# A change to a kernel

A Trainium2 kernel in raw Bass. Each change is traced through the code before it is run; then its result is given, and at the end why.

## The inputs

From the reference program:

~~~python
D_MODEL = 1024
BATCH = 1
SEQ = 512
DEPTH = 1
DEC_BATCH = 1
DEC_SEQ = 32
PAST_LEN = 512
CHUNK = 64
HEAD_DIM = 64
N_HEADS = D_MODEL // HEAD_DIM
N_KV_HEADS = 4
GROUP = N_HEADS // N_KV_HEADS
WINDOW = 128
N_BUCKETS = 32
MAX_DISTANCE = 128
CONV_WIDTH = 3
D_CONV = D_MODEL
N_GROUPS = 8
EXPERTS_PER_GROUP = 8
N_EXPERTS = N_GROUPS * EXPERTS_PER_GROUP
TOP_K_IN_GROUP = 2
D_EXPERT = 512
EXPERT_BLOCK = 128
RMS_EPS = 1e-6
Q_COLS = N_HEADS * HEAD_DIM
KV_COLS = N_KV_HEADS * HEAD_DIM
COL_SIZES = (Q_COLS, KV_COLS, KV_COLS, D_CONV, D_CONV, D_CONV, D_MODEL, D_MODEL)
SPLIT_POINTS = tuple(int(v) for v in np.cumsum(COL_SIZES)[:-1])
IN_COLS = sum(COL_SIZES)
kernel_name = "hybrid_swa_shortconv_hiermoe_stream_step"
_drawn_inputs = setup_inputs
def setup_inputs(seed: int = 0) -> dict:
    key = jax.random.key(seed)
    ks = jax.random.split(key, 26)
    f32 = jnp.float32
    L = DEPTH
    rows = min(WINDOW, PAST_LEN)
    def nrm(k, shape, scale):
        return jax.random.normal(k, shape, f32) * scale
    return {
        "x_prompt": nrm(ks[0], (BATCH, SEQ, D_MODEL), 1.0),
        "x_sample": nrm(ks[1], (DEC_BATCH, DEC_SEQ, D_MODEL), 1.0),
        "state_attn_k": nrm(ks[2], (L, DEC_BATCH, rows, N_KV_HEADS, HEAD_DIM), 1.0),
        "state_attn_v": nrm(ks[3], (L, DEC_BATCH, rows, N_KV_HEADS, HEAD_DIM), 1.0),
        "state_conv": nrm(ks[4], (L, DEC_BATCH, CONV_WIDTH - 1, D_CONV), 1.0),
        "c_prompt": nrm(ks[5], (BATCH, D_MODEL), 1.0),
        "c_sample": nrm(ks[6], (DEC_BATCH, D_MODEL), 1.0),
        "rel_bias": nrm(ks[7], (N_BUCKETS, N_HEADS), 0.5),
        "w_ada": nrm(ks[8], (L, D_MODEL, 6 * D_MODEL), D_MODEL ** -0.5),
        "b_ada": nrm(ks[9], (L, 6 * D_MODEL), 0.02),
        "norm1_w": 1.0 + nrm(ks[10], (L, D_MODEL), 0.05),
        "w_in": nrm(ks[11], (L, D_MODEL, IN_COLS), D_MODEL ** -0.5),
        "q_norm_w": 1.0 + nrm(ks[12], (L, HEAD_DIM), 0.05),
        "k_norm_w": 1.0 + nrm(ks[13], (L, HEAD_DIM), 0.05),
        "attn_sinks": nrm(ks[14], (L, N_HEADS), 1.0),
        "conv_w": nrm(ks[15], (L, CONV_WIDTH, D_CONV), CONV_WIDTH ** -0.5),
        "w_out": nrm(ks[16], (L, D_MODEL, D_MODEL), D_MODEL ** -0.5),
        "norm2_w": 1.0 + nrm(ks[17], (L, D_MODEL), 0.05),
        "w_router_group": nrm(ks[18], (L, D_MODEL, N_GROUPS), D_MODEL ** -0.5),
        "b_router_group": nrm(ks[19], (L, N_GROUPS), 0.01),
        "w_router_expert": nrm(ks[20], (L, N_GROUPS, D_MODEL, EXPERTS_PER_GROUP), D_MODEL ** -0.5),
        "b_router_expert": nrm(ks[21], (L, N_GROUPS, EXPERTS_PER_GROUP), 0.01),
        "w_gate": nrm(ks[22], (L, N_EXPERTS, D_MODEL, D_EXPERT), D_MODEL ** -0.5),
        "w_up": nrm(ks[23], (L, N_EXPERTS, D_MODEL, D_EXPERT), D_MODEL ** -0.5),
        "w_down": nrm(ks[24], (L, N_EXPERTS, D_EXPERT, D_MODEL), D_EXPERT ** -0.5),
    }
def setup_inputs(seed=0):
    import zlib
    import numpy as np
    out = dict(_drawn_inputs(seed))
    spreads = {}
    factors = {'q_norm_w': 8.0, 'attn_sinks': 15.204, 'b_router_group': 8.0, 'b_router_expert': 5.416}
    for name, (base, spread) in spreads.items():
        noise = np.random.default_rng([zlib.crc32(name.encode()), seed]).standard_normal(out[name].shape)
        drawn = base * np.exp(spread * noise) if base else spread * noise
        out[name] = jnp.asarray(drawn.astype(out[name].dtype))
    for name, factor in factors.items():
        out[name] = (out[name] * factor).astype(out[name].dtype)
    return out
~~~

## The kernel

This version passes the check below. Parts that the changes do not touch are left out, as marked.

~~~python
from contextlib import ExitStack
import concourse.bass as bass
from concourse import mybir
F32 = mybir.dt.float32
F32R = mybir.dt.float32r
BF16 = mybir.dt.bfloat16
F16 = mybir.dt.float16
U32 = mybir.dt.uint32
I32 = mybir.dt.int32
ALU = mybir.AluOpType
ACT = mybir.ActivationFunctionType
AX = mybir.AxisListType
P = 128
D = 1024
KT8 = D // P
SEQ = 512
DEC = 32
WIN = 128
HD = 64
# ... lines 20 to 23 left out
NE = NG * EPG
DE = 512
EPS = 1e-6
PAD = 2
NT = PAD + SEQ + PAD + DEC
HALF = NT // 2
SAMP = PAD + SEQ + PAD
TILES = [(PAD + P * t, P, 0) for t in range(SEQ // P)] + [(SAMP, DEC, 1)]
NTT = len(TILES)
NTOK = SEQ + DEC
# ... lines 34 to 40 left out
NSING = NE // 2
NDOUB = 17
NBLK = NSING + NDOUB
NBODY = NSING // 2
OOB = 2048.0
HOLE = 41
NLEAD = 4
ONE_EACH, TWO_EACH = 3, 10
ORDER = (0, 1, 4, 2, 3)
O_EXP, O_SING, O_DOUB = 0, NE + NDOUB, NE + NDOUB + NSING + 1
O_SUM = O_DOUB + NDOUB + 1
O_N = O_SUM + 2
R_N1, R_CW, R_ST, R_QN, R_KN, R_C, R_ALL = 0, 8, 32, 48, 49, 50, 66
class Chain:
# ... lines 55 to 60 left out
    def enter(self, i, per, first=0):
        self.start, self.per = self.base + self.n - first * per, per
        self.base, self.n = self.start + i * per, 0
# ... lines 64 to 66 left out
def encoder_step(nc, ins, outs):
    g = ins
    y_p, y_s, nk_p, nv_p, ncv_p, nk_s, nv_s, ncv_s = outs
    with ExitStack() as ctx:
# ... lines 71 to 88 left out
        yc_dram = nc.dram_tensor("yc_dram", [2 * NTOK, D], F32).ap()
# ... lines 90 to 95 left out
        ident = sb("ident", [P, P])
# ... lines 97 to 111 left out
        oinfo = sb("oinfo", [1, O_N], I32)
# ... lines 113 to 134 left out
        qraw, q2, rq, _, sga, sgc, tmpA, cbuf, cu, cv, tB = named
# ... lines 136 to 161 left out
        x1 = region(0, NTT * D).rearrange("p (t n) -> p t n", t=NTT)
# ... lines 163 to 240 left out
        xg = [region(o, D), region(o + D, D)]
        xT = [region(o + 2 * D, D).rearrange("p (k n) -> p k n", k=KT8), kvcur[:, 0:D].rearrange("p (k n) -> p k n", k=KT8)]
        yb = [region(o + 3 * D, D), region(o + 4 * D, D)]
# ... lines 244 to 246 left out
        y_home = [wdoub[t // 2][:, 2 * D * (t % 2):2 * D * (t % 2) + 2 * D] for t in range(NTT)]
# ... lines 248 to 256 left out
        ps = ctx.enter_context(nc.psum_tensor("ps", [P, 8, 512], F32))
# ... lines 258 to 295 left out
        const_rdy, zero_rdy = sem("const_rdy"), sem("zero_rdy")
# ... lines 297 to 314 left out
        route_cst, M_rdy, cum_mm, dest_rdy = (sem(n) for n in ("route_cst", "M_rdy", "cum_mm", "dest_rdy"))
        slot_mm, table_rdy, oinfo_rdy = sem("slot_mm"), sem("table_rdy"), sem("oinfo_rdy")
        slot_used = [sem(f"slot_used{i}") for i in range(6)]
        doub_ld, doub_used = ([sem(f"doub_{n}{i}") for i in range(3)] for n in ("ld", "used"))
        list_rdy, flag_rdy = sem("list_rdy"), sem("flag_rdy")
# ... lines 320 to 323 left out
        fin_rdy, zero_st, sums_rdy, hot_rdy, last_mm = (sem(n) for n in ("fin_rdy", "zero_st", "sums_rdy", "hot_rdy", "last_mm"))
# ... lines 325 to 341 left out
        def window(t):
# ... lines 343 to 346 left out
            return SEQ, 0, WIN + DEC
        def token_cols(t):
            c0, rows, _ = TILES[t]
# ... lines 350 to 356 left out
        def _(sp):
            for t in range(NTT):
                sp.dma_start(xt[t][0:TILES[t][1], :], x_rows[t]).then_inc(tile_ld[t], 16)
# ... lines 360 to 362 left out
                    sp.dma_start(wv, w_in[:, :, C_V:C_V + 256]).then_inc(wv_ld, 16)
            sp.dma_start(wk, w_in[:, :, C_K:C_K + 256]).then_inc(wk_ld, 16)
            for i in range(6):
# ... lines 366 to 373 stand in the diff
            for a in range(2):
                sp.wait_ge(kn_rdy, a + 1)
                for h in range(2):
                    sp.dma_start(kTd[HD * (1 - h):HD * (1 - h) + HD, 2 * a + h, :],
                                 kTd[HD * h:HD * h + HD, 2 * a + h, :]).then_inc(kdup_st, 16)
# ... lines 379 to 387 stand in the diff
                    sp.dma_start(wi[i], w_in[:, :, bass.ds(WI_COL[i] + P + P * j, P)]).then_inc(wi_ld[i], 16)
                    if i == 2:
                        sp.wait_ge(ada_mm, j + 5)
                        sp.dma_start(wstage[0], w_ada[:, :, bass.ds(5 * 512 + 512 * j, 512)]).then_inc(ada_ld[0], 16)
# ... lines 392 to 396 left out
            sp.dma_start(g1bc[:, 0, :], bass.AP(mod_dram, 2 * D, [[0, P], [1, D]])).then_inc(g1_ld, 16)
# ... lines 398 to 403 left out
            for q in range(4):
                sp.dma_start(xq[32 * q:32 * q + 32, :], g["x_sample"][0, :, 256 * q:256 * q + 256]).then_inc(mods_ld, 16)
                sp.dma_start(g1q[32 * q:32 * q + 32, :], bass.AP(mod_dram, 8 * D + 256 * q, [[0, 32], [1, 256]])).then_inc(mods_ld, 16)
            for dst, part in ((a2bc, 4), (b2bc, 3)):
                sp.dma_start(dst[0:DEC, 1, :], bass.AP(mod_dram, (6 + part) * D, [[0, DEC], [1, D]])).then_inc(mods_ld, 16)
            for s in range(2):
# ... lines 410 to 415 stand in the diff
            sp.wait_ge(mix_mm, NTT)
            for s in (1, 3, 4):
                sp.dma_start(ws[:, s, :], mats[s // 2][FIRST + s % 2]).then_inc(slot_ld[s], 16)
            sp.dma_start(wdoub[0], mats[0][0]).then_inc(doub_ld[0], 16)
            sp.wait_ge(rt_mm, NTT)
            sp.wait_ge(xg_ld[0], 16)
# ... lines 422 to 424 left out
            def expert(item):
                return sp.value_load(oinfo[0:1, bass.ds(item + O_EXP, 1)], min_val=0, max_val=NE - 1)
            def flag(at, most=1):
                return sp.value_load(oinfo[0:1, bass.ds(at, 1)], min_val=0, max_val=most)
            def load_single(blk):
                of = [expert(2 * blk + e) for e in range(2)]
                chunks = flag(blk + O_SING, 2)
                def half_loads(halves):
                    for s in range(6):
                        if s % 2 in halves:
                            sp.wait_ge(slot_used[s], blk)
                            sp.dma_start(ws[:, s, :], mats[s // 2][bass.ds(of[s % 2], 1)].rearrange("e p n -> p (e n)")).then_inc(slot_ld[s], 16)
                        else:
                            sp.sem_inc(slot_ld[s], 16)
                with sp.If(chunks > 1):
                    half_loads((0, 1))
                with sp.If(chunks < 2):
                    with sp.If(chunks > 0):
                        half_loads((0,))
            def load_double(k):
                of = expert(k + NE)
                for s in range(3):
                    sp.wait_ge(doub_used[s], k + 1)
                    sp.dma_start(wdoub[s], mats[s][bass.ds(of, 1)].rearrange("e p n -> p (e n)")).then_inc(doub_ld[s], 16)
            with sp.Fori(0, NLEAD + 1) as i:
                load_single(2 * i + 1)
                load_single(2 * i + 2)
            def body(k, doubles):
                load_single(2 * k + (2 * NLEAD + 1))
                for d in doubles:
                    more = flag(d + O_DOUB)
                    with sp.If(more > 0):
                        load_double(d)
                load_single(2 * k + (2 * NLEAD + 2))
            with sp.Fori(1, ONE_EACH) as k:
                body(k, (k,))
            with sp.Fori(ONE_EACH, TWO_EACH) as k:
# ... lines 462 to 464 left out
            sp.wait_ge(list_rdy, 3)
            blocks = sp.value_load(oinfo[0:1, O_SUM:O_SUM + 1], min_val=1, max_val=NSING)
            pairs = sp.value_load(oinfo[0:1, O_SUM + 1:O_SUM + 2], min_val=16, max_val=16 * NDOUB)
            sp.wait_ge(y_free[0], blocks)
            sp.wait_ge(y_st[1], pairs)
            for t, (_, rows, _) in enumerate(TILES):
                sp.dma_start(y_home[t][0:rows, :],
                             yc_dram[2 * P * t:2 * P * t + 2 * rows, :].rearrange("(p c) n -> p (c n)", c=2)).then_inc(tile_ld[t], 16)
            for t, (_, rows, _) in enumerate(TILES):
                sp.wait_ge(fin_rdy, t + 1)
                sp.dma_start(y_rows[t], y_home[t][0:rows, 0:D]).then_inc(out_st, 16)
# ... lines 476 to 478 left out
        def _(pool):
            ch = Chain(pool, pool_ch)
            pool.memset(ident[:], 0.0).then_inc(const_rdy, 1)
            pool.memset(ones[:], 1.0).then_inc(const_rdy, 1)
            pool.memset(bones[:], 0.0).then_inc(const_rdy, 1)
            pool.wait_ge(const_rdy, 3)
            pool.affine_select(out=ident[:], in_=ident[:], compare_op=ALU.not_equal, fill=1.0, base=0,
                               pattern=[[-1, P]], channel_multiplier=1).then_inc(const_rdy, 1)
            pool.affine_select(out=upper[:], in_=ones[:], compare_op=ALU.is_gt, fill=0.0, base=0,
                               pattern=[[1, P]], channel_multiplier=-1).then_inc(const_rdy, 1)
            for h in range(2):
                pool.wait_ge(const_rdy, 5 + h)
                pool.memset(bones[HD * h:HD * h + HD, HD * h:HD * h + HD], 1.0).then_inc(const_rdy, 1)
            pool.wait_ge(const_rdy, 7)
# ... lines 493 to 506 left out
            pool.dma_start(sink, bass.AP(g["attn_sinks"].tensor, 0, [[0, P], [1, NH]])).then_inc(misc_ld, 16)
# ... lines 508 to 548 left out
            pool.tensor_copy(vcur[:, :, :], vT[:, :, 0:HD]).then_inc(kcur_rdy, 1)
# ... lines 550 to 553 left out
            pool.dma_start(rb72[:, 0:NG], bass.AP(g["b_router_group"].tensor, 0, [[0, P], [1, NG]])).then_inc(router_ld, 16)
            pool.dma_start(rb72[:, NG:72], bass.AP(g["b_router_expert"].tensor, 0, [[0, P], [1, NE]])).then_inc(router_ld, 16)
            with pool.Fori(0, NJ - 1) as j:
# ... lines 557 to 568 left out
                pool.tensor_copy(vcur[:, :, :], vT[:, :, bass.ds(HD * kv, HD)]).then_inc(kcur_rdy, 1)
# ... lines 570 to 574 left out
            pool.memset(kvcur[:, :], 0.0).then_inc(route_cst, 1)
            pool.wait_ge(route_cst, 1)
            pool.iota(iota64, [[1, NE]], base=0, channel_multiplier=0, allow_small_or_imprecise_dtypes=True).then_inc(route_cst, 1)
            pool.memset(wts[:, :, :, :], 0.0).then_inc(route_cst, 1)
            pool.iota(iota128, [[1, P]], base=0, channel_multiplier=0, allow_small_or_imprecise_dtypes=True).then_inc(route_cst, 1)
            pool.iota(icol, [[0, 1]], base=0, channel_multiplier=1, allow_small_or_imprecise_dtypes=True).then_inc(route_cst, 1)
            pool.iota(bedges, [[1, NBLK]], base=0, channel_multiplier=0, allow_small_or_imprecise_dtypes=True).then_inc(route_cst, 1)
            pool.iota(tokc, [[P, NTT]], base=-1024, channel_multiplier=1, allow_small_or_imprecise_dtypes=True).then_inc(route_cst, 1)
            pool.iota(qoff, [[CAP, 2]], base=1, channel_multiplier=0, allow_small_or_imprecise_dtypes=True).then_inc(route_cst, 1)
            pool.wait_ge(h2_rdy, 3)
            pool.memset(xg[0], 0.0).then_inc(route_cst, 1)
            pool.memset(onesrow, 1.0).then_inc(route_cst, 1)
            pool.wait_ge(mix_mm, NTT)
            pool.iota(val, [[2 * P, NTT], [1, 2]], base=-int(OOB), channel_multiplier=2,
                      allow_small_or_imprecise_dtypes=True).then_inc(route_cst, 1)
# ... lines 590 to 592 left out
            pool.dma_start(h2_dram[P * ORDER[-1] + HD:P * ORDER[-1] + P, :], h2b[HD:P, (NTT - 1) % 2, :]).then_inc(h2_half_st, 16)
            chs = (ch, Chain(pool, pool_ch2))
            def gather(col, c):
                chs[c](pool.tensor_copy(cur[:, c:c + 1], toki[:, col]))
                hold(nc.gpsimd)
                pool.indirect_dma_start(
                    out=xg[c], out_offset=None, in_=h2_dram,
                    in_offset=bass.IndirectOffsetOnAxis(ap=cur[:, c:c + 1], axis=0),
                    bounds_check=NTOK - 1, oob_is_err=False).then_inc(xg_ld[c], 16)
            def weights_of(k, c, first, at):
                chs[c](pool.tensor_copy(cur[:, at:at + 1], dsti[:, bass.ds(k + first, 1)]))
                hold(nc.gpsimd)
                pool.indirect_dma_start(
                    out=wsl[:, 2 * c:2 * c + 2], out_offset=None, in_=w_dram,
                    in_offset=bass.IndirectOffsetOnAxis(ap=cur[:, at:at + 1], axis=0),
                    bounds_check=2 * NTOK - 1, oob_is_err=False).then_inc(wsl_ld[c], 16)
            def next_rows(k, c, first):
# ... lines 610 to 613 left out
                gather(bass.ds(k + (first + ahead), 1), c)
            def scatter(k, c, at):
                pool.wait_ge(y_dve[c], k + 1)
                hold(nc.gpsimd)
                pool.indirect_dma_start(
                    out=yc_dram, out_offset=bass.IndirectOffsetOnAxis(ap=cur[:, at:at + 1], axis=0),
                    in_=yb[c], in_offset=None,
                    bounds_check=2 * NTOK - 1, oob_is_err=False).then_inc(y_st[c], 16)
            def single(k, u, before=True):
                if before:
                    scatter(k - 1, 0, (4, 2)[u])
                weights_of(k, 0, 0, (2, 4)[u])
                if before:
                    pool.wait_ge(y_st[0], 16 * k)
                    hold(nc.gpsimd).then_inc(y_free[0], 1)
                next_rows(k, 0, 0)
            def double(k, before=True):
                if before:
                    pool.wait_ge(y_st[1], 16 * k)
                    hold(nc.gpsimd).then_inc(y_free[1], 1)
                weights_of(k, 1, NSING, 3)
                next_rows(k, 1, NSING)
                scatter(k, 1, 3)
# ... lines 637 to 642 stand in the diff
            pool.indirect_dma_start(
                out=xg[0], out_offset=None, in_=h2_dram,
                in_offset=bass.IndirectOffsetOnAxis(ap=cur[:, 0:1], axis=0),
                bounds_check=NTOK - 1, oob_is_err=False).then_inc(xg_ld[0], 16)
            pool.wait_ge(list_rdy, 1)
            total = ends_s[0:1, NE - 1:NE]
            singles, doubles = obuf[0:1, O_SING:O_SING + NSING], obuf[0:1, O_DOUB:O_DOUB + NDOUB]
            pool.memset(obuf[0:1, O_SING:O_SUM], 0.0).then_inc(flag_rdy, 1)
# ... lines 651 to 660 left out
            pool.tensor_copy(oinfo[0:1, O_SING:O_SUM], obuf[0:1, O_SING:O_SUM]).then_inc(oinfo_rdy, 1)
            pool.wait_ge(mxT_mm[0], 1)
            pool.wait_ge(xg_ld[0], 16)
            pool.wait_ge(table_rdy, 3)
            gather(slice(1, 2), 0)
            ch(pool.memset(xg[1], 0.0))
# ... lines 667 to 686 stand in the diff
                singles_at(k, NLEAD)
                doubles_at(k)
            for c in range(2):
                chs[c].leave(ONE_EACH)
            with pool.Fori(ONE_EACH, TWO_EACH) as k:
                chs[0].enter(k, 4, ONE_EACH)
                chs[1].enter(k, 4, ONE_EACH)
                singles_at(k, NLEAD)
                doubles_at(2 * k - ONE_EACH)
# ... lines 696 to 706 stand in the diff
            pool.wait_ge(hot_rdy, 2)
            pool.tensor_scalar(last_hot, token_iota, last_tok, None, ALU.is_equal).then_inc(hot_rdy, 1)
            for t, (_, rows, _) in enumerate(TILES):
                pool.wait_ge(tile_ld[t], 32)
                pool.tensor_tensor(y_home[t][0:rows, 0:D], y_home[t][0:rows, 0:D], y_home[t][0:rows, D:2 * D],
                                   ALU.add).then_inc(sums_rdy, 1)
        @block.tensor
        def _(pe):
            pe.wait_ge(const_rdy, 7)
            pe.wait_ge(rows_ld, 16 * 9)
            nc.tensor.transpose(ps[:, 6, 0:R_ALL], pack[:, :], ident[0:R_ALL, 0:R_ALL]).then_inc(setup_mm, 1)
# ... lines 718 to 720 left out
            for a in range(2):
                last = nc.tensor.transpose(ps[:, 6, P + P * a:2 * P + P * a], pastk[:, P * a:P * a + P], ident[:, :])
# ... lines 723 to 733 left out
            def x_transposes(t):
                _, rows, _ = TILES[t]
# ... lines 736 to 740 left out
                for k in range(KT8):
                    last = nc.tensor.transpose(ps[:, b + k // 4, P * (k % 4):P * (k % 4) + rows],
                                               xt[t][0:rows, P * k:P * k + P], ident[0:rows, 0:rows])
# ... lines 744 to 782 left out
            def v_rows(t):
                c0, rows, _ = TILES[t]
# ... lines 785 to 823 left out
            def turn(j):
# ... lines 825 to 832 left out
                def scores(t):
                    c0, _, _ = TILES[t]
                    k0, _, n = window(t)
# ... lines 836 to 843 left out
                    for hh in range(2):
                        nc.tensor.matmul(ps[:, S_BANK[t % 2][hh], 0:n], qT[HD * hh:HD * hh + HD, c0:c0 + P],
                                         kcur[HD * hh:HD * hh + HD, k0:k0 + n], start=True, stop=True).then_inc(s_mm, 1)
                    if t >= 1:
                        ada(j, t - 1)
                def p_transposes(t):
                    _, w0, n = window(t)
# ... lines 851 to 860 left out
                def p_times_v(t):
                    rows = TILES[t][1]
                    _, w0, n = window(t)
# ... lines 864 to 887 left out
            def mix(n, hooks=()):
                t = ORDER[n]
                c0, rows, _ = TILES[t]
# ... lines 891 to 945 left out
            nc.tensor.transpose(ps[0:32, 7, 0:P], convo[:, :, :].rearrange("p r j -> p (r j)"), ident[:, :]).then_inc(outT_mm, 1)
# ... lines 947 to 976 left out
            def experts_of_items():
                pe.wait_ge(list_rdy, 2)
                nc.tensor.matmul(ps[0:1, 5, 0:P], expc, ident[:, :], start=True, stop=True).then_inc(slot_mm, 1)
# ... lines 980 to 1016 left out
            def single(blk, between=()):
                def second_half():
                    pe.wait_ge(mxT_dve[0], blk + 1)
                pe.wait_ge(mxT_act[0], blk + 1)
                between = [(3, second_half), *between]
                for m in range(2):
                    w = [ws[:, 2 * m + e, :].rearrange("p (k n) -> p k n", k=KT8) for e in range(2)]
                    gate_up(0, m, w, [(slot_ld[2 * m + e], 16 * blk + 16) for e in range(2)], slot_used[2 * m:2 * m + 2],
                            between if m == 0 else ())
                rows_transposed(blk + 1, 0)
                hidden_transposed(blk, 0)
                pe.wait_ge(hTm_rdy[0], blk + 1)
                w = [ws[:, 4 + e, :].rearrange("p (k n) -> p k n", k=4) for e in range(2)]
                down(w, [(slot_ld[4 + e], 16 * blk + 16) for e in range(2)], slot_used[4:6])
                pe.wait_ge(mxT_act[0], blk + 2)
                pe.wait_ge(mxT_dve[0], blk + 2)
# ... lines 1033 to 1044 left out
            rows_transposed(0, 0)
            experts_of_items()
            single(0, [(3, slots_of_tokens)])
            pe.wait_ge(oinfo_rdy, 2)
# ... lines 1049 to 1059 stand in the diff
                pe.wait_ge(mxT_dve[1], 1)
                w = wdoub[0].rearrange("p (k n) -> p k n", k=KT8)
                gate_up(1, 0, [w, w], [(doub_ld[0], 16)], [doub_used[0]], into=7)
            def first_double_up():
# ... lines 1064 to 1070 left out
            def doubles_at(k):
                doubles = pe.value_load(oinfo[0:1, bass.ds(k + O_DOUB, 1)], min_val=0, max_val=1)
                with pe.If(doubles > 0):
                    double(k)
            for i, part in ((1, first_double_gate), (2, first_double_up), (3, first_double_down)):
# ... lines 1076 to 1081 stand in the diff
            with pe.Fori(ONE_EACH, TWO_EACH) as k:
# ... lines 1083 to 1102 stand in the diff
            ch = Chain(act, act_ch)
            for r0, n, src in ((R_N1, 8, g["norm1_w"].rearrange("l (k p) -> (l k) p", p=P)),
                               (R_CW, 24, g["conv_w"].rearrange("l r (k p) -> (l r k) p", p=P)),
                               (R_ST, 16, g["state_conv"].rearrange("l b r (k p) -> (l b r k) p", p=P)),
# ... lines 1107 to 1109 left out
            for r0, name in ((R_QN, "q_norm_w"), (R_KN, "k_norm_w")):
                for h in range(2):
                    act.dma_start(pack[r0:r0 + 1, HD * h:HD * h + HD], g[name]).then_inc(rows_ld, 16)
# ... lines 1113 to 1116 left out
            act.dma_start(nk_s[0, 0, 0:WIN - DEC], g["state_attn_k"][0, 0, DEC:WIN]).then_inc(out_st, 16)
            act.dma_start(nv_s[0, 0, 0:WIN - DEC], g["state_attn_v"][0, 0, DEC:WIN]).then_inc(out_st, 16)
# ... lines 1119 to 1122 left out
            for t, (_, rows, _) in enumerate(TILES):
# ... lines 1124 to 1127 left out
            nc.scalar.activation(biasrow[0:NH, :], ps[0:NH, 4, 0:NREL], ACT.Copy, scale=float(HD) ** 0.5).then_inc(brow_rdy, 1)
            act.wait_ge(ab_rdy, 1)
            for t, (c0, rows, s) in enumerate(TILES):
# ... lines 1131 to 1144 left out
            def root(count):
                act.wait_ge(ss_mm, count)
                nc.scalar.activation(halves(rq), ps[:, 6:8, 0:HALF], ACT.Sqrt, bias=epsc, scale=1.0 / HD).then_inc(ss_used, 1)
# ... lines 1148 to 1159 left out
            def turn(j):
                square(a_free, 2 + 3 * j)
                root(j + 3)
                if isinstance(j, int):
                    act.wait_ge(outT_rdy, 2)
                    act.dma_start(nk_p[0, 0].rearrange("s h d -> s (h d)"), kout[:, 0, :]).then_inc(kout_st, 16)
                    act.dma_start(nk_s[0, 0, WIN - DEC:WIN].rearrange("s h d -> s (h d)"), kout[0:DEC, 1, :]).then_inc(kout_st, 16)
                act.wait_ge(proj_mm, 6 * j + 4)
                nc.scalar.activation(halves(cbuf), both(1), ACT.Copy).then_inc(b_free, 1)
                for i, (t, hh) in enumerate(ITEMS):
                    rows = TILES[t][1]
                    _, w0, n = window(t)
# ... lines 1172 to 1198 left out
            for t in range(NTT - 1):
                act.dma_start(x1[:, t, :], x_rows[t]).then_inc(x1_ld, 16)
            act.wait_ge(ada_st, 32 * NJ)
            act.wait_ge(merged_rdy, NJ)
            for dst, part in ((a2bc, 4), (b2bc, 3)):
                act.dma_start(dst[:, 0, :], bass.AP(mod_dram, part * D, [[0, P], [1, D]])).then_inc(g1_ld, 16)
            act.dma_start(n2bc, bass.AP(g["norm2_w"].tensor, 0, [[0, P], [1, D]])).then_inc(g1_ld, 16)
# ... lines 1206 to 1208 left out
            def norm_rows(n):
# ... lines 1210 to 1218 left out
                ch(nc.scalar.activation(h2b[0:rows, n % 2, :], x1[0:rows, t, :], ACT.Square, accum_out=ssq2[0:rows, t:t + 1]))
                nc.scalar.activation(ssq2[0:rows, t:t + 1], ssq2[0:rows, t:t + 1], ACT.Sqrt, bias=epsc[0:rows, :],
                                     scale=1.0 / D).then_inc(sq2_rdy, 1)
            def h2_out(n):
                t = ORDER[n]
                rows = TILES[t][1]
                act.wait_ge(h2_rdy, n + 1)
                rows = rows if n < NTT - 1 else HD
                act.dma_start(h2_dram[P * t:P * t + rows, :], h2b[0:rows, n % 2, :]).then_inc(h2_st[n % 2], 16)
            def h2T_out(n):
                rows = TILES[ORDER[n]][1]
# ... lines 1230 to 1245 left out
            def hidden(k, c, gate_done):
                act.wait_ge(*gate_done)
                nc.scalar.activation(sg, ps[:, 0, :], ACT.Silu).then_inc(silu_rdy[c], 1)
                if c == 0:
                    rows_out(k + 1, 0)
            rows_out(0, 0)
            nc.scalar.activation(xT[0][:, 4:8, :], ps[:, 3, :].rearrange("p (k n) -> p k n", k=4), ACT.Copy).then_inc(mxT_dve[0], 1)
            act.wait_ge(wts_rdy, 1)
            act.dma_start(w_dram[0:8 * P, :].rearrange("(t p c) s -> p t (c s)", t=4, c=2),
                          wts[:, 0:4].rearrange("p t c s -> p t (c s)")).then_inc(w_st, 16)
# ... lines 1256 to 1266 stand in the diff
                    rows_out(k, 1)
                    hidden(k, 1, (doub_used[0], k + 2))
            singles_at(0, 0)
            singles_at(1, 0)
            rows_out(0, 1)
            singles_at(2, 0)
# ... lines 1273 to 1275 left out
            singles_at(3, 0)
            singles_at(NLEAD, 0)
            with act.Fori(1, ONE_EACH) as k:
                singles_at(k, NLEAD)
                doubles_at(k)
            with act.Fori(ONE_EACH, TWO_EACH) as k:
# ... lines 1282 to 1288 stand in the diff
            ch = Chain(dve, dve_ch)
            V = nc.vector
            dve.wait_ge(setup_mm, 1)
# ... lines 1292 to 1294 left out
            for t, (_, rows, _) in enumerate(TILES):
                V.tensor_scalar(xt[t][0:rows, :], xt[t][0:rows, :], rstd[0:rows, t:t + 1], None, ALU.mult).then_inc(xn_rdy, 1)
            dve.wait_ge(setup_mm, 3)
            for a in range(2):
                for h in range(2):
                    last = V.tensor_copy(kTd[HD * h:HD * h + HD, 2 * a + h, SEQ:SEQ + WIN],
                                         ps[HD * h:HD * h + HD, 6, P + P * a:2 * P + P * a])
# ... lines 1302 to 1314 left out
            def modulated(t):
                c0, rows, s = TILES[t]
# ... lines 1317 to 1353 left out
            def turn(j):
# ... lines 1355 to 1363 left out
                if isinstance(j, int):
                    for i, rows in enumerate((WIN, DEC)):
                        dve.wait_ge(outT_mm, 4)
                        V.tensor_copy(kout[0:rows, i, :].rearrange("p (b a d) -> p a b d", b=2, a=2),
                                      ps[0:rows, 4:8:2, 2 * HD * i:2 * HD * i + 2 * HD].rearrange("p a (b d) -> p a b d", b=2)).then_inc(outT_rdy, 1)
# ... lines 1369 to 1371 left out
                for i, (t, hh) in enumerate(ITEMS):
                    rows = TILES[t][1]
                    _, w0, n = window(t)
# ... lines 1375 to 1387 left out
                for i, (t, hh) in enumerate(ITEMS):
                    rows = TILES[t][1]
                    _, w0, n = window(t)
# ... lines 1391 to 1408 left out
                V.tensor_tensor(tmpA[:, SAMP:NT], ps[:, OS_BANK, 0:DEC], sga[:, SAMP:NT], ALU.mult).then_inc(oT_used, 1)
# ... lines 1410 to 1427 left out
            def residual(n):
# ... lines 1429 to 1442 left out
                V.tensor_tensor(x1[:, t, :], x1[:, t, :], mtmp, ALU.add).then_inc(x1_rdy, 1)
            def modulate(n):
                t = ORDER[n]
                _, rows, s = TILES[t]
# ... lines 1447 to 1451 left out
            def top_two(n):
# ... lines 1453 to 1469 left out
                V.tensor_tensor(M2[r, 2 * t:2 * t + 2, :], iota64[r, :].rearrange("p (o n) -> p o n", o=1).to_broadcast([rows, 2, NE]),
                                eid[r, t, :].rearrange("p (i o) -> p i o", o=1).to_broadcast([rows, 2, NE]), ALU.is_equal).then_inc(M_rdy, 1)
# ... lines 1472 to 1475 left out
            dve.wait_ge(route_cst, 3)
# ... lines 1477 to 1491 left out
            V.tensor_tensor(gsh, logit[:, :, 0:NG], gm8[:, :, 0:1].to_broadcast([P, NTT, NG]), ALU.subtract).then_inc(top_rdy, 1)
            V.tensor_tensor(dlt, em8[:, :, 1], em8[:, :, 0], ALU.subtract).then_inc(top_rdy, 1)
            M4 = M2.rearrange("p (t c) n -> p t c n", c=2)
            dve.wait_ge(route_cst, 11)
# ... lines 1496 to 1525 left out
            V.tensor_tensor(ends_s, ends[:, 0:NE], shift_e, ALU.add).then_inc(list_rdy, 1)
# ... lines 1527 to 1529 left out
            dve.wait_ge(list_rdy, 1)
# ... lines 1531 to 1533 left out
            V.tensor_reduce(expc, cmpe, AX.X, ALU.add).then_inc(list_rdy, 1)
# ... lines 1535 to 1547 left out
            V.tensor_scalar(oinfo[0:1, O_EXP:O_EXP + NE + NDOUB], ps[0:1, 5, 0:NE + NDOUB], float(NE - 1), None, ALU.min).then_inc(oinfo_rdy, 1)
# ... lines 1549 to 1561 left out
            ch(V.tensor_reduce(obuf[0:1, O_SUM:O_SUM + 1], step[0:1, 1:NSING], AX.X, ALU.add))
            ch(V.tensor_tensor(obuf[0:1, O_SUM + 1:O_SUM + 2], ends[0:1, 2 * NE - 1:2 * NE], ends[0:1, NE - 1:NE], ALU.subtract))
            V.tensor_scalar(oinfo[0:1, O_SUM:O_SUM + 1], obuf[0:1, O_SUM:O_SUM + 1], 1.0, None, ALU.add)
            V.tensor_scalar(oinfo[0:1, O_SUM + 1:O_SUM + 2], obuf[0:1, O_SUM + 1:O_SUM + 2], 16.0, None, ALU.mult).then_inc(list_rdy, 1)
# ... lines 1566 to 1579 left out
            def hidden(k, c, up_done, down_done):
                products(k, c, up_done)
                if c == 0:
                    rows_out(k + 1, 0)
                outputs(k, c, down_done)
# ... lines 1585 to 1588 left out
            def outputs(k, c, down_done, bank=6):
# ... lines 1590 to 1594 left out
                V.tensor_scalar(yb[c], g2bc[:, 0, :], wsl[:, 2 * c:2 * c + 1], None, ALU.mult).then_inc(y_mid[c], 1)
                dve.wait_ge(y_mid[c], 2 * k + 1)
                V.scalar_tensor_tensor(out=yb[c], in0=g2bc[:, 1, :], scalar=wsl[:, 2 * c + 1:2 * c + 2], in1=yb[c],
# ... lines 1598 to 1600 left out
                V.tensor_tensor(yb[c].rearrange("p (h n) -> p h n", h=2), ps[:, 4:6, :], yb[c].rearrange("p (h n) -> p h n", h=2),
                                ALU.mult).then_inc(y_dve[c], 1)
            for c in range(2):
                hold(nc.vector).then_inc(y_free[c], 1)
# ... lines 1605 to 1617 stand in the diff
                    rows_out(k, 1)
                    hidden(k, 1, (doub_used[1], k + 2), (doub_used[2], k + 2))
            singles_at(0, 0)
            singles_at(1, 0)
            rows_out(0, 1)
            singles_at(2, 0)
            products(0, 1, (doub_used[1], 2))
            singles_at(3, 0)
            outputs(0, 1, (doub_used[2], 2), 7)
            singles_at(NLEAD, 0)
            with dve.Fori(1, ONE_EACH) as k:
                singles_at(k, NLEAD)
                doubles_at(k)
            with dve.Fori(ONE_EACH, TWO_EACH) as k:
# ... lines 1632 to 1648 stand in the diff
    for col in range(NREL - 1):
        rel = col - 255
        n = abs(rel)
        b = n if n < 8 else 8 + min(7, max(k for k in range(8) if n * n >= 64 * 2 ** k))
# ... lines 1653 to 1657 left out
_OUTS = [(1, SEQ, D), (1, DEC, D), (1, 1, WIN, NKV, HD), (1, 1, WIN, NKV, HD), (1, 1, 2, D),
         (1, 1, WIN, NKV, HD), (1, 1, WIN, NKV, HD), (1, 1, 2, D)]
def kernel(**inputs):
# ... lines 1661 to 1671 left out
    outs = [nc.dram_tensor(f"out_{i}", shape, F32, kind="ExternalOutput").ap() for i, shape in enumerate(_OUTS)]
# ... lines 1673 to 1675 left out
~~~

## The check

Each version is built for the chip and then run in the instruction-level simulator with its race detector on. The run must end, and the outputs must be finite and agree with the reference within bounds. A version can fail by a data race, a semaphore race, a deadlock, NaN or inf, wrong values, a read of memory that it has not written, or a refusal by the build. The simulator fills memory that was never written with NaN and refuses most reads of bytes that still belong to an earlier tile.

## Change 1, to the kernel above

~~~diff
--- before.py
+++ after.py
@@ -366,8 +366,6 @@
                 sp.dma_start(wi[i], w_in[:, :, WI_COL[i]:WI_COL[i] + P]).then_inc(wi_ld[i], 16)
             sp.wait_ge(ada_mm, 4)
             sp.dma_start(wo_at[0].rearrange("p (k n) -> p k n", n=D), w_out[:, 0:3, :]).then_inc(wo_ld, 16)
-            sp.wait_ge(const_rdy, 7)
-            sp.dma_start(yc_dram[0:4, :].rearrange("r (a n) -> (r a) n", n=HD), ident[0:HD, HD:P]).then_inc(zero_st, 16)
             sp.wait_ge(v_mm, NTT)
             sp.wait_ge(proj_mm, 2)
             sp.dma_start(wstage[0], w_ada[:, :, 4 * 512:5 * 512]).then_inc(ada_ld[0], 16)
@@ -379,9 +377,6 @@
             sp.wait_ge(v_rdy, NTT)
             sp.dma_start(nv_p[0, 0].rearrange("s h d -> s (h d)"), vT[:, 3, :]).then_inc(out_st, 16)
             sp.dma_start(nv_s[0, 0, WIN - DEC:WIN].rearrange("s h d -> s (h d)"), vT[0:DEC, 5, :]).then_inc(out_st, 16)
-            sp.wait_ge(zero_st, 16)
-            sp.dma_start(yc_dram[4:2 * NTOK, :].rearrange("(a r) n -> a (r n)", r=4),
-                         bass.AP(yc_dram.tensor, 0, [[0, NTOK // 2 - 1], [1, 4 * D]])).then_inc(zero_st, 16)
             with sp.Fori(0, NJ - 1) as j:
                 for i in range(6):
                     sp.wait_ge(proj_mm, 2 + 6 * j + i + 1)
@@ -410,6 +405,10 @@
                 sp.dma_start(g2bc[:, s, :], bass.AP(mod_dram, (6 * s + 5) * D, [[0, P], [1, D]])).then_inc(mods_ld, 16)
             for s in (2, 5):
                 sp.dma_start(ws[:, s, :], mats[s // 2][FIRST + s % 2]).then_inc(slot_ld[s], 16)
+            sp.wait_ge(route_cst, 10)
+            sp.dma_start(yc_dram[0:8 * P, :].rearrange("(a p) n -> p a n", p=P),
+                         xg[0].rearrange("p (a n) -> p a n", a=1).to_broadcast([P, 8, D])).then_inc(zero_st, 16)
+            sp.dma_start(yc_dram[8 * P:2 * NTOK, :], xg[0][0:2 * DEC, :]).then_inc(zero_st, 16)
             sp.wait_ge(xq_rdy, 1)
             for q in range(4):
                 sp.dma_start(x1[0:DEC, 4, 256 * q:256 * q + 256], xq[32 * q:32 * q + 32, :]).then_inc(x1s_ld, 16)
@@ -637,6 +636,7 @@
             for i in range(2):
                 pool.wait_ge(h2_st[i], 16 * ((NTT + 1 - i) // 2))
             pool.wait_ge(h2_half_st, 16)
+            pool.wait_ge(zero_st, 32)
             pool.wait_ge(route_cst, 10)
             pool.wait_ge(table_rdy, 1)
             hold(nc.gpsimd)
@@ -667,20 +667,22 @@
             gather(slice(NSING, NSING + 1), 1)
             pool.wait_ge(w_st, 32)
             pool.wait_ge(oinfo_rdy, 2)
-            def singles_at(i, at):
-                for u in range(2):
-                    chunks = pool.value_load(oinfo[0:1, bass.ds(2 * i + (O_SING + 2 * at + u), 1)], min_val=0, max_val=2)
-                    with pool.If(chunks > 0):
-                        single(2 * i + (2 * at + u), u, not (isinstance(i, int) and i == 0 and u == 0))
+            def singles_at(i, at, u=0):
+                chunks = pool.value_load(oinfo[0:1, bass.ds(2 * i + (O_SING + 2 * at + u), 1)], min_val=0, max_val=2)
+                with pool.If(chunks > 0):
+                    single(2 * i + (2 * at + u), u, not (isinstance(i, int) and i + at == 0 and u == 0))
+                    if u == 0:
+                        singles_at(i, at, 1)
             def doubles_at(k):
                 doubles = pool.value_load(oinfo[0:1, bass.ds(k + O_DOUB, 1)], min_val=0, max_val=1)
                 with pool.If(doubles > 0):
                     double(k)
-            pool.wait_ge(zero_st, 32)
             for i in range(NLEAD):
                 singles_at(i, 0)
             double(0, False)
             singles_at(NLEAD, 0)
+            pool.wait_ge(list_rdy, 3)
+            blocks = pool.value_load(oinfo[0:1, O_SUM:O_SUM + 1], min_val=1, max_val=NSING)
             with pool.Fori(1, ONE_EACH) as k:
                 chs[0].enter(k, 4, 1)
                 chs[1].enter(k, 2, 1)
@@ -696,11 +698,8 @@
                 doubles_at(2 * k + (1 - ONE_EACH))
             for c in range(2):
                 chs[c].leave(TWO_EACH)
-            with pool.Fori(TWO_EACH, NBODY - NLEAD) as k:
-                chs[0].enter(k, 4, TWO_EACH)
+            for k in range(TWO_EACH, NBODY - NLEAD):
                 singles_at(k, NLEAD)
-            pool.wait_ge(list_rdy, 3)
-            blocks = pool.value_load(oinfo[0:1, O_SUM:O_SUM + 1], min_val=1, max_val=NSING)
             pool.tensor_copy(last_tok, toki[:, bass.ds(blocks - 1, 1)]).then_inc(hot_rdy, 1)
             pool.iota(token_iota, pattern=[[1, NTOK]], base=0, channel_multiplier=0,
                       allow_small_or_imprecise_dtypes=True).then_inc(hot_rdy, 1)
@@ -1049,11 +1048,12 @@
             second = pe.value_load(oinfo[0:1, O_SING + 1:O_SING + 2], min_val=0, max_val=2)
             with pe.If(second > 0):
                 single(1)
-            def singles_at(i, at):
-                for u in range(2):
-                    chunks = pe.value_load(oinfo[0:1, bass.ds(2 * i + (O_SING + 2 * at + u), 1)], min_val=0, max_val=2)
-                    with pe.If(chunks > 0):
-                        single(2 * i + (2 * at + u))
+            def singles_at(i, at, u=0):
+                chunks = pe.value_load(oinfo[0:1, bass.ds(2 * i + (O_SING + 2 * at + u), 1)], min_val=0, max_val=2)
+                with pe.If(chunks > 0):
+                    single(2 * i + (2 * at + u))
+                    if u == 0:
+                        singles_at(i, at, 1)
             def first_double_gate():
                 rows_transposed(0, 1)
                 pe.wait_ge(mxT_act[1], 1)
@@ -1076,6 +1076,8 @@
                 singles_at(i, 0)
                 part()
             singles_at(NLEAD, 0)
+            pe.wait_ge(list_rdy, 3)
+            blocks = pe.value_load(oinfo[0:1, O_SUM:O_SUM + 1], min_val=1, max_val=NSING)
             with pe.Fori(1, ONE_EACH) as k:
                 singles_at(k, NLEAD)
                 doubles_at(k)
@@ -1083,20 +1085,19 @@
                 singles_at(k, NLEAD)
                 doubles_at(2 * k - ONE_EACH)
                 doubles_at(2 * k + (1 - ONE_EACH))
-            with pe.Fori(TWO_EACH, NBODY - NLEAD) as k:
+            for k in range(TWO_EACH, NBODY - NLEAD):
                 singles_at(k, NLEAD)
-            pe.wait_ge(list_rdy, 3)
-            blocks = pe.value_load(oinfo[0:1, O_SUM:O_SUM + 1], min_val=1, max_val=NSING)
-            for h in range(2):
-                nc.tensor.matmul(ps[:, h, :], ident[:, :], x1[:, 0, 512 * h:512 * h + 512], start=True, stop=False)
             pe.wait_ge(hot_rdy, 3)
             pe.wait_ge(y_dve[0], blocks)
             for t, (_, rows, _) in enumerate(TILES):
                 if t == 4:
                     pe.wait_ge(fin_rdy, 1)
+                    for h in range(2):
+                        nc.tensor.matmul(ps[0:rows, h, :], ident[0:rows, 0:rows], x1[0:rows, t, 512 * h:512 * h + 512],
+                                         start=True, stop=False)
                 for h in range(2):
                     last = nc.tensor.matmul(ps[0:rows, 2 * (t % 4) + h, :], last_hot[:, P * t:P * t + rows],
-                                            yb[0][:, 512 * h:512 * h + 512], start=(t > 0), stop=True)
+                                            yb[0][:, 512 * h:512 * h + 512], start=(t < 4), stop=True)
                 last.then_inc(last_mm, 1)
         @block.scalar
         def _(act):
@@ -1256,11 +1257,12 @@
             act.dma_start(w_dram[8 * P:2 * NTOK, :].rearrange("(p c) s -> p (c s)", c=2),
                           wts[0:DEC, 4].rearrange("p c s -> p (c s)")).then_inc(w_st, 16)
             act.wait_ge(oinfo_rdy, 2)
-            def singles_at(i, at):
-                for u in range(2):
-                    chunks = act.value_load(oinfo[0:1, bass.ds(2 * i + (O_SING + 2 * at + u), 1)], min_val=0, max_val=2)
-                    with act.If(chunks > 0):
-                        hidden(2 * i + (2 * at + u), 0, (slot_used[1], 2 * i + (2 * at + u + 1)))
+            def singles_at(i, at, u=0):
+                chunks = act.value_load(oinfo[0:1, bass.ds(2 * i + (O_SING + 2 * at + u), 1)], min_val=0, max_val=2)
+                with act.If(chunks > 0):
+                    hidden(2 * i + (2 * at + u), 0, (slot_used[1], 2 * i + (2 * at + u + 1)))
+                    if u == 0:
+                        singles_at(i, at, 1)
             def doubles_at(k):
                 doubles = act.value_load(oinfo[0:1, bass.ds(k + O_DOUB, 1)], min_val=0, max_val=1)
                 with act.If(doubles > 0):
@@ -1282,7 +1284,7 @@
                 singles_at(k, NLEAD)
                 doubles_at(2 * k - ONE_EACH)
                 doubles_at(2 * k + (1 - ONE_EACH))
-            with act.Fori(TWO_EACH, NBODY - NLEAD) as k:
+            for k in range(TWO_EACH, NBODY - NLEAD):
                 singles_at(k, NLEAD)
         @block.vector
         def _(dve):
@@ -1605,13 +1607,14 @@
             for m in range(3):
                 hold(nc.vector).then_inc(doub_used[m], 1)
             dve.wait_ge(oinfo_rdy, 2)
-            def singles_at(i, at):
-                for u in range(2):
-                    chunks = dve.value_load(oinfo[0:1, bass.ds(2 * i + (O_SING + 2 * at + u), 1)], min_val=0, max_val=2)
-                    with dve.If(chunks > 0):
-                        k = 2 * i + (2 * at + u)
-                        done = 2 * i + (2 * at + u + 1)
-                        hidden(k, 0, (slot_used[3], done), (slot_used[5], done))
+            def singles_at(i, at, u=0):
+                chunks = dve.value_load(oinfo[0:1, bass.ds(2 * i + (O_SING + 2 * at + u), 1)], min_val=0, max_val=2)
+                with dve.If(chunks > 0):
+                    k = 2 * i + (2 * at + u)
+                    done = 2 * i + (2 * at + u + 1)
+                    hidden(k, 0, (slot_used[3], done), (slot_used[5], done))
+                    if u == 0:
+                        singles_at(i, at, 1)
             def doubles_at(k):
                 doubles = dve.value_load(oinfo[0:1, bass.ds(k + O_DOUB, 1)], min_val=0, max_val=1)
                 with dve.If(doubles > 0):
@@ -1632,17 +1635,27 @@
                 singles_at(k, NLEAD)
                 doubles_at(2 * k - ONE_EACH)
                 doubles_at(2 * k + (1 - ONE_EACH))
-            with dve.Fori(TWO_EACH, NBODY - NLEAD) as k:
+            for k in range(TWO_EACH, NBODY - NLEAD):
                 singles_at(k, NLEAD)
-            for t, (_, rows, _) in enumerate(TILES):
-                y0 = y_home[t][0:rows, 0:D]
+            def with_residual(t):
+                y0 = y_home[t][0:TILES[t][1], 0:D]
                 dve.wait_ge(sums_rdy, t + 1)
-                if t > 0:
-                    ch(V.tensor_tensor(y0, y0, x1[0:rows, t, :], ALU.add))
+                ch(V.tensor_tensor(y0, y0, x1[0:TILES[t][1], t, :], ALU.add))
+            def with_last(t):
+                rows, b = TILES[t][1], 2 * (t % 4)
+                y0 = y_home[t][0:rows, 0:D].rearrange("p (h n) -> p h n", h=2)
+                dve.wait_ge(sums_rdy, t + 1)
                 dve.wait_ge(last_mm, t + 1)
-                b = 2 * (t % 4)
-                V.tensor_tensor(y0.rearrange("p (h n) -> p h n", h=2), ps[0:rows, b:b + 2, :],
-                                y0.rearrange("p (h n) -> p h n", h=2), ALU.add).then_inc(fin_rdy, 1)
+                V.tensor_tensor(y0, ps[0:rows, b:b + 2, :], y0, ALU.add).then_inc(fin_rdy, 1)
+            with_residual(0)
+            with_residual(1)
+            with_last(0)
+            with_residual(2)
+            with_last(1)
+            with_residual(3)
+            with_last(2)
+            with_last(3)
+            with_last(4)
 def bucket_onehot():
     import numpy as np
     table = np.zeros((32, NREL), np.float32)
~~~

### Trace

1. The hunks in order.
 - SP, early: removes the `const_rdy` wait and the `ident`-sourced zero DMA into `yc_dram[0:4]` (`zero_st`).
 - SP, before the `NJ` loop: removes the `zero_st` 16 wait and the DRAM-to-DRAM fill of `yc_dram[4:1088]`.
 - SP, before `xq_rdy`: adds `wait_ge(route_cst, 10)` and two DMAs from `xg[0]` over `yc_dram`, 16 each on `zero_st`.
 - Pool, before the first indirect gather: adds `wait_ge(zero_st, 32)`.
 - Pool lists: second single nested in the first's `If`; the `zero_st` 32 wait is moved; `list_rdy` 3 and `blocks` are read earlier; the tail loop is unrolled, without `enter`.
 - PE: same nesting; `blocks` read earlier; tail unrolled; the identity matmul on `x1` moves from t=0 to t=4; `start` becomes `t < 4`.
 - Act: nesting and unrolled tail.
 - DVE: nesting and unrolled tail; the final sums are split into `with_residual` and `with_last`.

2. Removed zero DMAs. Their increments took `zero_st` to 16 and then 32; the waiters were SP at 16 (removed) and Pool at 32 (moved). The new pair again gives 2 × 16 = 32, so the count holds. The removed `const_rdy` 7 wait guarded only the `ident` read in that block, as far as the printed lines show.

3. Shapes of the new fill. `yc_dram` has 2 × NTOK = 1088 rows. The first DMA covers 8P = 1024 rows as [128, 8, 1024], from `xg[0]` viewed as [128, 1, 1024] and broadcast to 8. A source may repeat; the destination names each element once. The second covers rows 1024 to 1087, 64 rows, from `xg[0][0:64]`. All 1088 rows are covered. Both sides are f32 if `xg` is, and the existing gather puts rows of that width there.

4. When does `route_cst` reach 10? Pool's printed increments are: `kvcur` memset 1, `iota64` 2, `wts` 3, `iota128` 4, `icol` 5, `bedges` 6, `tokc` 7, `qoff` 8. Then comes `pool.wait_ge(h2_rdy, 3)`, and after it `pool.memset(xg[0], 0.0)` gives 9 and `onesrow` gives 10. After `mix_mm`, `val` gives 11. DVE's `dve.wait_ge(route_cst, 11)` fits exactly that count, and `pool.wait_ge(route_cst, 1)` after the first memset fits it as the first. So 10 cannot be reached until Pool has passed `h2_rdy` 3.

5. What does `h2_rdy` 3 stand for? Act's `h2_out(n)` has `act.wait_ge(h2_rdy, n + 1)` before it stores `h2b[0:rows, n % 2, :]` for tile `ORDER[n]`. The count is therefore one per n: 1 after n=0, 2 after n=1, 3 after n=2. With `ORDER = (0, 1, 4, 2, 3)` those are tiles 0, 1 and 4. The third is the sample tile, 32 rows.

6. What does tile 4's h2 need? `norm_rows(2)` on Act runs `activation(h2b[0:rows, ...], x1[0:rows, t, :], ACT.Square, accum_out=ssq2...)` with t=4, then the `Sqrt` that increments `sq2_rdy`. The modulated row depends on that normalisation. So `x1[0:32, 4, :]` must hold data before n=2 can finish. The bodies of `modulate` and the waits in `norm_rows` are left out.

7. Who writes `x1[:, 4, :]`? Act's loads are `for t in range(NTT - 1): act.dma_start(x1[:, t, :], x_rows[t])`, which covers tiles 0 to 3 only. The sample goes another way: SP loads `xq` in four 32-partition quarters, something signals `xq_rdy`, and SP runs `sp.dma_start(x1[0:DEC, 4, 256 * q:256 * q + 256], xq[32 * q:32 * q + 32, :]).then_inc(x1s_ld, 16)`. These four DMAs are the only printed writers of the sample's residual rows before the norm. Their own semaphore `x1s_ld` exists for the reader.

8. Where does the new wait stand against those DMAs? SP's order is now: loads for slots 2 and 5, then `sp.wait_ge(route_cst, 10)`, the two zero DMAs, then `sp.wait_ge(xq_rdy, 1)` and the four DMAs into `x1[0:DEC, 4]`. A wait on SP's stream holds back everything later on that stream. The cycle is:
 - SP at `route_cst` 10 waits for Pool's `onesrow` memset;
 - Pool at `h2_rdy` 3 waits for the h2 of tile 4;
 - tile 4's h2 waits for `x1[0:32, 4, :]`;
 - that is written by DMAs SP issues only after `route_cst` 10.
 Could `h2_rdy` reach 3 without tile 4? Were it raised more than once per n, `act.wait_ge(h2_rdy, n + 1)` would let a store go before its row was made. Could the norm of tile 4 start without `x1s_ld`? Then the version before the change would read rows that a DMA had not yet written. Neither fits the printed lines. In the old code this stretch went straight to `xq_rdy`, so the cycle was absent. It is closed on every schedule: the values are fixed counts, not timings.

9. Is there any other source of the tenth increment? Lines 570 to 574 and 590 to 592 of Pool are left out. The first group precedes the increment that Pool waits for as number 1, and the second follows `val`. The 11 that DVE waits for equals the printed total, so no spare increment is seen.

10. Remaining Pool changes. `zero_st` 32 now precedes the gather that overwrites `xg[0]`, which orders the zero DMAs' reads before it; it also still precedes every scatter. The nested single relies on block flags that never rise again after 0; the flags' computation is left out. In the unrolled tail, k is an int of at least `TWO_EACH`, so `i + at == 0` is false and `before` is true. `single(0, 0)` is the only one with `before` false, as in the old test.

11. `blocks` read earlier. `list_rdy` 3 comes from DVE's printed write to `oinfo[O_SUM + 1]`, right after the one to `oinfo[O_SUM]` and itself before DVE's expert loop, so the earlier wait adds no visible dependence on later work.

12. PE end. Tiles 0 to 3 use banks 0 to 7 with `start=True`, one group per bank. At t=4, after `fin_rdy` 1, banks 0 and 1 get the identity product with `start=True, stop=False`, then the `last_hot` product with `start=False`. By the Trainium skill's PSUM page the flagged matmul clears the bits of its bank and quadrants and the next one adds where the bit is set; both write the same 32 rows and 512 columns, so the sum is right. DVE adds `x1` for tiles 0 to 3 by `with_residual`, and tile 4 gets it from PE: each residual is added once. `with_last` runs in order 0 to 4, so `fin_rdy` t+1 still means tile t. `with_last(0)` increments `fin_rdy` before PE needs it for t=4, and no cycle arises there.

13. Weighing. The end-of-kernel rework and the coverage of the zero fill hold where printed. The moved zero fill sits ahead of the SP loads that its own source depends on, through `route_cst` 10, `h2_rdy` 3 and tile 4 at position 2 of `ORDER`. This comes before any expert work and is certain on every schedule. The forecast is that SP, Pool, Act and DVE wait on one another for ever.

Verdict before the run: it deadlocks (chance of passing: 4 in 100).

### Result

The version deadlocked.

~~~text
DeadlockException: Deadlock detected!
simulate(): machine quiescent with 21 timeline(s) still parked — deadlock:
  core 0 I-1367: parked on SemWait { wait: SyncWait { sync_type: semaphore, id: 194, ant_name: Some("h2_rdy"), wait_mode: sem_ge_imm, wait_value: Some(3), wait_reg: None }, receive_overhead_ns: 35 }
  core 0 I-179: parked on SemWait { wait: SyncWait { sync_type: semaphore, id: 201, ant_name: Some("route_cst"), wait_mode: sem_ge_imm, wait_value: Some(10), wait_reg: None }, receive_overhead_ns: 0 }
  core 0 I-3867: parked on SemWait { wait: SyncWait { sync_type: semaphore, id: 194, ant_name: Some("h2_rdy"), wait_mode: sem_ge_imm, wait_value: Some(3), wait_reg: None }, receive_overhead_ns: 12 }
  core 0 I-6352: parked on SemWait { wait: SyncWait { sync_type: semaphore, id: 192, ant_name: Some("x1s_ld"), wait_mode: sem_ge_imm, wait_value: Some(64), wait_reg: None }, receive_overhead_ns: 4 }
  core 0 I-7326: parked on SemWait { wait: SyncWait { sync_type: semaphore, id: 190, ant_name: Some("sq2_rdy"), wait_mode: sem_ge_imm, wait_value: Some(3), wait_reg: None }, receive_overhead_ns: 7 }
[cut]
~~~

## Trying a fix

Step 8 found this cycle. I-179 is parked at `route_cst` 10, two waits stand at `h2_rdy` 3, and `x1s_ld` 64 is the 4 × 16 of the unissued `x1[0:DEC, 4]` DMAs. `sq2_rdy` 3 is tile 4's norm. The message is cut. The zero fill must follow those DMAs.

~~~diff
--- before.py
+++ after.py
@@ -406,11 +406,11 @@
             for s in (2, 5):
                 sp.dma_start(ws[:, s, :], mats[s // 2][FIRST + s % 2]).then_inc(slot_ld[s], 16)
+            sp.wait_ge(xq_rdy, 1)
+            for q in range(4):
+                sp.dma_start(x1[0:DEC, 4, 256 * q:256 * q + 256], xq[32 * q:32 * q + 32, :]).then_inc(x1s_ld, 16)
             sp.wait_ge(route_cst, 10)
             sp.dma_start(yc_dram[0:8 * P, :].rearrange("(a p) n -> p a n", p=P),
                          xg[0].rearrange("p (a n) -> p a n", a=1).to_broadcast([P, 8, D])).then_inc(zero_st, 16)
             sp.dma_start(yc_dram[8 * P:2 * NTOK, :], xg[0][0:2 * DEC, :]).then_inc(zero_st, 16)
-            sp.wait_ge(xq_rdy, 1)
-            for q in range(4):
-                sp.dma_start(x1[0:DEC, 4, 256 * q:256 * q + 256], xq[32 * q:32 * q + 32, :]).then_inc(x1s_ld, 16)
             sp.wait_ge(mix_mm, NTT)
             for s in (1, 3, 4):
~~~

The sample's residual DMAs now issue before SP waits for `route_cst` 10, so tile 4's norm can finish and Pool can clear `xg[0]`. The loads after `mix_mm` serve expert work, which follows. `zero_st` still reaches 32 before Pool's first gather. The remaining risk is a fault in the list nesting, the unrolled tail or the final sums that the early stop hid; nothing printed shows one, so a pass is likely. Chance of passing: 85 in 100.

The patched version passed the check.

The pass shows that, on these inputs, no cycle is met once the four `x1` DMAs precede `sp.wait_ge(route_cst, 10)`; the patched version was not run on a chip. The patch cures the fault and adds no wait; every part of the change stays. By the printed lines the fill could also stand later, but it must come before `sp.wait_ge(xg_ld[0], 16)`, since Pool's first gather waits for `zero_st` 32. No run tested a later place, and the waits behind `mix_mm` and `rt_mm` are left out. The nesting, unrolled tail and final sums passed together; no run tested them alone.

## Why change 1 failed

The deciding rule is that a wait holds every later instruction of its stream, so an engine cannot wait for a count whose producer needs what that engine issues afterwards. Before the change SP went from the slot 2 and 5 loads straight to `sp.wait_ge(xq_rdy, 1)`. A chip would hang too; the Trainium skill's page on debugging hangs lists an unsatisfiable set of semaphore waits as a cause.

The trace in hindsight. The forecast was right. Step 8 decided it, resting on step 4's count, step 5's tile order and step 7's writers. The failing run bears out what steps 6 and 8 inferred about left-out waits, since waits on `x1s_ld` and `sq2_rdy` are parked. It also agrees with step 9 that no spare increment of `route_cst` exists. Step 10 rested on left-out code for the block flags; the patched version's pass shows no fault there on these inputs.

To carry over. When a wait is inserted into an engine's stream, follow the awaited count back to its producer and check that the producer needs nothing which that same stream issues after the wait.
